# A change to a kernel

A Trainium2 kernel in raw Bass. Each change is traced through the code before it is run; then its result is given, and at the end why.

## The inputs

From the reference program:

~~~python
D_MODEL = 1024
BATCH = 1
SEQ = 512
DEPTH = 1
DEC_BATCH = 8
DEC_SEQ = 8
PAST_LEN = 1024
PAGE_SIZE = 128
HEAD_DIM = 64
N_HEADS = D_MODEL // (2 * HEAD_DIM)
N_KV_HEADS = N_HEADS // 2
KV_GROUP = N_HEADS // N_KV_HEADS
ATTN_WIDTH = N_HEADS * HEAD_DIM
KV_WIDTH = N_KV_HEADS * HEAD_DIM
N_IDX_HEADS = 8
IDX_DIM = 64
TOPK_MAX = 256
Q_BLOCK = 128
ROPE_THETA = 10000.0
POOL_WINDOWS = (2, 4, 8, 16)
N_POOL_GROUPS = len(POOL_WINDOWS)
POOL_WIDTH = D_MODEL // 2
POOL_GROUP = POOL_WIDTH // N_POOL_GROUPS
POOL_HIST = max(POOL_WINDOWS) - 1
N_GROUPS = 4
EXPERTS_PER_GROUP = 8
N_EXPERTS = N_GROUPS * EXPERTS_PER_GROUP
TOP_K = 2
D_EXPERT = D_MODEL // 2
MOE_BLOCK = 128
RMS_EPS = 1e-6
SEGMENTS = (ATTN_WIDTH, KV_WIDTH, KV_WIDTH, N_IDX_HEADS * IDX_DIM, IDX_DIM, N_IDX_HEADS,
            POOL_WIDTH, D_MODEL, D_MODEL)
PROJ_WIDTH = sum(SEGMENTS)
kernel_name = 'dsa_pool_gated_hmoe_step'
~~~

The reference program's inputs, by name, type and shape:

~~~text
x_prompt: float32 [1, 512, 1024]
x_sample: float32 [8, 8, 1024]
cache_k: float32 [1, 80, 128, 4, 64]
cache_v: float32 [1, 80, 128, 4, 64]
cache_idx_k: float32 [1, 80, 128, 64]
state_pool: float32 [1, 8, 15, 512]
page_table: int32 [8, 8]
attn_norm_g: float32 [1, 1024]
w_in: float32 [1, 1024, 4168]
w_pool: float32 [1, 4, 128, 128]
pool_scale: float32 [1, 512]
w_branch_attn: float32 [1, 512, 1024]
w_branch_pool: float32 [1, 512, 1024]
w_out: float32 [1, 1024, 1024]
ffn_norm_g: float32 [1, 1024]
w_router_group: float32 [1, 1024, 4]
b_router_group: float32 [1, 4]
w_router_expert: float32 [1, 1024, 32]
b_router_expert: float32 [1, 32]
w_exp_gate: float32 [1, 32, 1024, 512]
w_exp_up: float32 [1, 32, 1024, 512]
w_exp_down: float32 [1, 32, 512, 1024]
final_norm_g: float32 [1024]
~~~

## The kernel

This version passes the check below. Parts that the changes do not touch are left out, as marked.

~~~python
import numpy as np
from contextlib import ExitStack
import concourse.bass as bass
from concourse import mybir
F32 = mybir.dt.float32
BF16 = mybir.dt.bfloat16
I32 = mybir.dt.int32
ALU = mybir.AluOpType
ACT = mybir.ActivationFunctionType
AX = mybir.AxisListType.X
P = 128
D = 1024
KD = D // P
SEQ, DB, DS = 512, 8, 8
NS = DB * DS
NT = SEQ + NS
PAST, PAGE = 1024, 128
NPAGE = PAST // PAGE
NPHYS = DB * NPAGE * 5 // 4
LS = PAST + DS
HD, NH, NKV, NI = 64, 8, 4, 8
HALF = HD // 2
TILES = 5
PT_TILES = SEQ // P
SEL_P = min(256, SEQ // 4)
SEL_S = min(256, LS // 4)
WINDOWS = (2, 4, 8, 16)
NG = len(WINDOWS)
HIST = max(WINDOWS) - 1
UW = D // 2
EG, EPG = 4, 8
NE = EG * EPG
DE = D // 2
KE = DE // P
CAP = 64
MAXB = -(-NT // CAP)
NB = MAXB - 1
FIRST = NE * CAP
SLOTS = NE * CAP * MAXB
ABSENT = 1 << 16
NEG = 1e30
LOW = -3e38
SCALE = HD ** -0.5
EPS = 1e-6
C_Q, C_K, C_QI, C_KI, C_U, C_GA, C_GB = 0, 512, 1024, 1536, 1608, 2120, 3144
KIW = HD + NI
QIW = NI * HD + KIW
QIH = QIW // 2
HN = NT // 2
def rows_of(i):
    return P if i < PT_TILES else NS
def split_rows(i, n):
    return rows_of(i) == 64 and n == 512
def constants():
# ... lines 55 to 93 left out
    parts["iota"] = np.tile(np.arange(max(NE, CAP)), (P, 1))
    parts["base"] = np.tile(np.arange(NE) * CAP, (P, 1))
    parts["jump"] = np.tile(FIRST - CAP + np.arange(NE) * (NB - 1) * CAP, (P, 1))
# ... lines 97 to 102 left out
    where, at = {}, 0
# ... lines 104 to 107 left out
def program(nc, consts, where, x_prompt, x_sample, cache_k, cache_v, cache_idx_k, state_pool, page_table,
# ... lines 109 to 115 left out
    def token_rows(prompt, sample, tail):
        p = prompt[0, 0].rearrange(f"s {tail} -> s ({tail})") if " " in tail else prompt[0, 0]
        s = sample[0].rearrange(f"b s {tail} -> (b s) ({tail})")
        return [p[i * P:(i + 1) * P, :] for i in range(PT_TILES)] + [s]
# ... lines 120 to 122 left out
    GR = P // NPAGE
    RP = PAGE // GR
# ... lines 125 to 129 left out
    with ctx:
        AW = 53200
        arena = ctx.enter_context(nc.sbuf_tensor("arena", [P, AW], F32))
        psum = ctx.enter_context(nc.psum_tensor("psum", [P, 8 * 512], F32))
        sems = {}
        def sem(name):
            sems[name] = ctx.enter_context(nc.semaphore(name))
            return sems[name]
        def at(off, *dims, rows=P):
            n = int(np.prod(dims))
            assert off + n <= AW, (off, dims)
            v = arena[0:rows, off:off + n]
            if len(dims) == 2:
                return v.rearrange("p (a b) -> p a b", b=dims[1])
            if len(dims) == 3:
                return v.rearrange("p (a b c) -> p a b c", b=dims[1], c=dims[2])
            return v
        def const(name, rows=P):
            o, n = where[name]
            return arena[0:rows, o:o + n]
        def bank(b, n=512, rows=slice(0, P), at0=0):
            return psum[rows, b * 512 + at0:b * 512 + at0 + n]
        cst_w = sum(n for _, n in where.values())
        XNT = 4160
        ATT = XNT + KD * NT
        POT = ATT + 4 * NT
        RING = max(POT + 4 * NT, ATT + KD * QIW)
        SLOT = KD * 512
        SMALL = RING + 2 * SLOT
# ... lines 159 to 184 left out
        KIR = o
# ... lines 186 to 189 left out
        MP = o
# ... lines 191 to 193 left out
        QZ = o
# ... lines 195 to 197 left out
        ZA = o
# ... lines 199 to 205 left out
        ZB = o
        o = ZA
        KT1 = QZ + 4 * NT
        PR = KT1 + 2 * LS
# ... lines 210 to 238 left out
        BANDS, GAR = where["bandcur"][0], KIR + 2048
# ... lines 240 to 250 left out
        SG = o
# ... lines 252 to 255 left out
        XR = o
        resid = at(o, TILES, D); o += TILES * D
        g2row = at(o, D); o += D
        fgrow = at(o, D); o += D
        wr = at(o, KD, P); o += KD * P
        assert o - XR == KE * D + KD * DE
        wd2, wg3 = at(XR, KE, D), at(XR + KE * D, KD, DE)
        rbias = at(o, EG + NE); o += EG + NE
        lg = at(o, TILES, EG + NE); o += TILES * (EG + NE)
        RT = o
        t32 = [at(o + j * 160, TILES, NE) for j in range(6)]; o += 960
        gmax, least, top1, top2, vdf, vex, gw, s1, s2, w1, w2, w_lo, w_hi, r1, r2 = (at(o + j * TILES, TILES) for j in range(15)); o += 15 * TILES
        ghot, gsh, gex = (at(o + j * TILES * EG, TILES, EG) for j in range(3)); o += 3 * TILES * EG
        ab = at(o, 80).bitcast(BF16).rearrange("p (t e) -> p t e", e=NE); o += 80
        dest = arena[:, o:o + 2 * TILES].bitcast(I32).rearrange("p (k t) -> p k t", t=TILES); o += 2 * TILES
        toki = arena[:, o:o + TILES].bitcast(I32); o += TILES
        flag = arena[:, o:o + 1].bitcast(I32); o += 1
        assert o <= AW, o
        W1 = SMALL - 12288
        assert W1 - D >= XNT + 4096 and SG + 128 + 5 * D <= GAR
        wg2 = at(XNT, KD, DE)
# ... lines 277 to 289 left out
        yo = [at(W1 - D + s * 512, 512) for s in range(2)]
# ... lines 291 to 304 left out
        YZ = (SLOTS - FIRST) // (8 * P)
        yg = [[at(W0 + (TILES * k + i) * D, D) for k in range(2)] for i in range(TILES)]
        yout = [at(W1 + i * D, D) for i in range(TILES)]
        xn2_d = nc.dram_tensor("xn2_d", (2 * NT, D // 2), F32, kind="Internal").ap()
        h_d = nc.dram_tensor("h_d", (NT, D), F32, kind="Internal").ap()
        tab_d = nc.dram_tensor("tab_d", (SLOTS, 1), I32, kind="Internal").ap()
        y_d = nc.dram_tensor("y_d", (SLOTS, D), F32, kind="Internal").ap()
# ... lines 312 to 318 left out
        S = {n: sem(n) for n in ("""
# ... lines 320 to 330 left out
        s_y = [sem(f"y_rows_in{i}") for i in range(TILES)]
        s_res = sem("resid_in")
# ... lines 333 to 338 left out
        M = [{n: sem(f"{n}{s}") for n in
# ... lines 340 to 342 left out
        RING_LOADS = [w_in_v[:, :, c:c + 512] for c in (C_Q, C_K, C_U)]
# ... lines 344 to 347 left out
        R_Q, R_KV, R_U, R_GATES, R_OUT = 0, 1, 2, 3, 9
        ring_total = [0, 0]
        RING_AT = []
# ... lines 351 to 353 left out
        RING_USED = [(S["jp"], v) for v in (10, 15, 20)] + [(S["g_done"], v) for v in (8, 16, 24, 32, 48, 64)]
        PRE, SAMPLE_G = 6, 22
        EARLY = SAMPLE_G + DB
        assert PRE <= 8 and EARLY <= 32 and EARLY - 16 <= 2 * len(gb_raw)
        QI_ORDER = [1, 2, 3, 4]
        QI_BANK = {1: 2, 2: 6, 3: 2, 4: 2}
        JOBS = [("qi", i) for i in QI_ORDER] + [("q", i) for i in range(TILES)] + [("k", i) for i in range(TILES)]
        T_JOB = [2, 4, 6, 8] + list(range(17, 27))
        T0 = T_JOB[-1]
        stored = {s: 0 for s in range(2)}
        STORED_AT = []
# ... lines 365 to 368 left out
        def stores_done(eng):
            eng.wait_ge(S["ki_out"], 16 * TILES)
            eng.wait_ge(S["v_out"], 16 * TILES)
            eng.wait_ge(S["u_out"], 32)
            for s in range(2):
                eng.wait_ge(s_rs[s], stored[s])
        block = ctx.enter_context(nc.Block())
        @block.sync
        def _(sp):
# ... lines 378 to 404 left out
            sp.dma_start(y_d[0:FIRST, :].rearrange("(p r) (h n) -> p (r h) n", p=P, h=2),
                         zrow.unsqueeze(1).to_broadcast([P, 2 * FIRST // P, 512])).then_inc(S["fill_out"], 16)
            for n in range(2, 4):
                load_ring(n)
            sp.wait_ge(S["je"], 15)
            sp.wait_ge(S["tp"], T_JOB[-1])
            for s in range(2):
                sp.wait_ge(s_rs[s], stored[s])
            sp.wait_ge(S["ki_out"], 16 * TILES)
            for b in range(DB):
# ... lines 415 to 421 left out
            for i in range(TILES):
                sp.dma_start(resid[0:rows_of(i), i, :], x_rows[i]).then_inc(s_res, 16)
            with nc.allow_non_contiguous_dma(reason="router weights and rows for all partitions"):
                sp.dma_start(g2row, ffn_norm_g.to_broadcast([P, D])).then_inc(S["late_in"], 16)
# ... lines 426 to 433 left out
            def flat(t):
                return t.rearrange("p k n -> p (k n)")
            def by_half(t):
                return t.rearrange("p (q t) n -> p q (t n)", q=2)
            def load_expert(i, s, first=False, gate=True, up=True):
                e = 2 * i + s
                m = M[s]
                if up and not first:
                    sp.wait_ge(m["gu_done"], i)
                if gate:
                    sp.dma_start(flat(wg[s]), g_v[bass.ds(e, 1), :, :].squeeze(0)).then_inc(m["wg_in"], 16)
                if up:
                    sp.dma_start(flat(wu[s]), u_v[bass.ds(e, 1), :, :].squeeze(0)).then_inc(m["wu_in"], 16)
                if not first:
                    sp.wait_ge(m["y_done"], i)
                sp.dma_start(by_half(wd[s]), d_v[bass.ds(e, 1), :, :].squeeze(0)).then_inc(m["wd_in"], 16)
            load_expert(0, 0, first=True)
            load_ring(8)
# ... lines 452 to 457 left out
            for i in range(TILES):
                r = rows_of(i)
                sp.wait_ge(S["h_add"], i + 1)
                sp.dma_start(h_d[i * P:i * P + r, :], resid[0:r, i, :]).then_inc(S["fill_out"], 16)
            sp.wait_ge(S["h_done"], TILES)
            sp.dma_start(flat(wu[1]), u_v[1]).then_inc(M[1]["wu_in"], 16)
# ... lines 464 to 479 left out
            sp.dma_start(flat(wu[0]), u_v[4]).then_inc(M[0]["wu_in"], 16)
            sp.wait_ge(M[0]["y_done"], 1)
            sp.wait_ge(M[0]["wd_in"], 32)
            sp.dma_start(by_half(wd[0]), d_v[4]).then_inc(M[0]["wd_in"], 16)
# ... lines 484 to 486 left out
            sp.dma_start(flat(wg[1]), g_v[5]).then_inc(M[1]["wg_in"], 16)
            sp.wait_ge(M[1]["y_done"], 1)
            sp.dma_start(by_half(wd[1]), d_v[3]).then_inc(M[1]["wd_in"], 16)
            load_expert(2, 1, gate=False)
# ... lines 491 to 493 left out
            for s in range(2):
# ... lines 495 to 498 left out
                for half, names in enumerate((("part_in", "part_in"), ("wg_in", "wu_in"))):
                    ks = slice(4 * half, 4 * half + 4)
                    for w, v, name in zip((wg[s], wu[s]), (g_v, u_v), names):
                        sp.dma_start(flat(w[:, ks, :]), v[NE - 2 + s, :, 4 * half * DE:4 * (half + 1) * DE]).then_inc((m if half else S)[name], 16)
                sp.wait_ge(m["y_done"], NE // 2 - 1)
                sp.dma_start(by_half(wd[s]), d_v[NE - 2 + s]).then_inc(m["wd_in"], 16)
            sp.wait_ge(s_res, 16 * TILES)
            for i in range(TILES):
                r = rows_of(i)
                sp.dma_start(resid[0:r, i, :], h_d[i * P:i * P + r, :]).then_inc(s_res, 16)
            sp.dma_start(fgrow, final_norm_g.unsqueeze(0).to_broadcast([P, D])).then_inc(s_res, 16)
            sp.wait_ge(S["flag_ready"], 1)
            over = sp.value_load(flag[0:1, 0:1], min_val=0, max_val=NT)
            with sp.If(over > CAP):
                with sp.Fori(0, NE) as e:
                    sp.wait_ge(OV["y_done"], e * NB + N0)
                    sp.dma_start(flat(wg[0]), g_v[bass.ds(e, 1), :, :].squeeze(0)).then_inc(OV["wg_in"], 16)
                    sp.dma_start(flat(wu[0]), u_v[bass.ds(e, 1), :, :].squeeze(0)).then_inc(OV["wu_in"], 16)
                    sp.dma_start(by_half(wd[0]), d_v[bass.ds(e, 1), :, :].squeeze(0)).then_inc(OV["wd_in"], 16)
            with sp.Else():
                sp.nop()
            for i in range(TILES):
                sp.wait_ge(S["fin_ready"], i + 1)
                sp.dma_start(y_rows[i], yout[i][0:rows_of(i), :]).then_inc(S["y_out"], 16)
# ... lines 523 to 526 left out
        def _(pe):
            jn, tn = [0], [0]
            def j_bank():
                if jn[0] >= 2:
                    pe.wait_ge(S["je"], jn[0] - 1)
                jn[0] += 1
                return 2 + (jn[0] - 1) % 2
            def t_bank():
                if tn[0] >= 2:
                    pe.wait_ge(S["te"], tn[0] - 1)
                tn[0] += 1
                return (tn[0] - 1) % 2
# ... lines 539 to 552 left out
            def ring_ready(n):
                pe.wait_ge(s_ring[n % 2], RING_AT[n])
            def qi_product(i):
                r = rows_of(i)
                pe.wait_ge(S["xn_ready"], 2 * (i + 1))
                b = QI_BANK[i]
                for k in range(KD):
                    lhs = xnT[:, k, i * P:i * P + r]
                    for half in range(2):
                        out = bank(b, QIH, slice(64 * half, 64 * half + 64)) if r == 64 else bank(b + half, QIH)
                        last = pe.matmul(out, lhs, wqi[:, k, QIH * half:QIH * half + QIH], start=(k == 0), stop=(k == KD - 1))
                last.then_inc(S["jp"], 1)
            def turn_x(i):
                r = rows_of(i)
                pe.wait_ge(S["dg_ready"], i + 1)
                for half in range(2):
                    g = 2 * i + half
                    if g >= 2:
                        pe.wait_ge(S["xn_ready"], g - 1)
                    for k in range(4):
                        kk = 4 * half + k
                        last = pe.matmul(bank(g % 2, r, at0=k * P), xin[i][0:r, kk * P:(kk + 1) * P], diag[i % 2][0:r, 0:r], start=True, stop=True)
                    last.then_inc(S["xt_done"], 1)
# ... lines 576 to 591 left out
            def turn(job, n_blocks, rows, width):
                pe.wait_ge(S["rope_done"], job + 1)
                b = t_bank()
                for k in range(n_blocks):
                    last = pe.transpose(bank(b, rows, at0=k * width), roped[job % 2][0:rows, k * P:(k + 1) * P], ident[0:rows, 0:rows])
                last.then_inc(S["tp"], 1)
            def turn_keys(*tiles):
                pe.wait_ge(S["ki_roped"], tiles[-1] + 1)
                b = t_bank()
                for n, i in enumerate(tiles):
                    last = pe.transpose(bank(b, P, at0=n * P), kir[:, i, :], ident)
                last.then_inc(S["tp"], 1)
            def index_prompt(j):
                i = QI_ORDER[j]
                L = P * (i + 1)
# ... lines 607 to 644 left out
            def turn_pages(bp):
                for b2 in range(2):
                    b = t_bank()
                    for rr in range(4):
                        last = pe.transpose(bank(b, P, at0=rr * P), idxk[:, 2 * bp + b2, rr * P:(rr + 1) * P], ident)
                    last.then_inc(S["tp"], 1)
# ... lines 651 to 711 left out
            U = len(units)
            pe.wait_ge(S["te"], tn[0])
            t0 = tn[0]
            def gate_part(n, k0, k1):
                slot, m, hh = R_GATES + n // 8, n % 8 // 2, n % 2
                if k0 == 0:
                    if n % 8 == 0:
                        ring_ready(slot)
                    if n >= 2:
                        pe.wait_ge(S["raw_ev"], n - 1 if n <= SAMPLE_G else n)
                for k in range(k0, k1):
                    last = pe.matmul(bank(2 + n % 2 if n < SAMPLE_G else 2, HN), ring[slot % 2][:, k, m * P:(m + 1) * P],
                                     xnT[:, k, HN * hh:HN * hh + HN], start=(k == 0), stop=(k == KD - 1))
                if k1 == KD:
                    last.then_inc(S["g_done"], 1)
# ... lines 727 to 825 left out
            def g_bank():
                n = len(evs)
                if n >= 4:
                    name, v = evs[n - 4]
                    pe.wait_ge(S[name], v)
                return 4 + n % 4
            def g_evac(name):
                counts[name] += 1
                evs.append((name, counts[name]))
# ... lines 835 to 871 left out
            def turn_2(i):
                r = rows_of(i)
                pe.wait_ge(S["h_add"], i + 1)
                for half in range(2):
                    g = 2 * i + half
                    if g >= 2:
                        pe.wait_ge(S["x2e"], g - 1)
                    for k in range(4):
                        kk = 4 * half + k
                        last = pe.transpose(bank(g % 2, r, at0=k * P), resid[0:r, i, kk * P:(kk + 1) * P], ident[0:r, 0:r])
                    last.then_inc(S["x2t"], 1)
            def route(i):
                r = rows_of(i)
                pe.wait_ge(S["x2e"], 2 * i + 2)
                if i >= 2:
                    pe.wait_ge(S["r_add"], i - 1)
                for k in range(KD):
                    last = pe.matmul(bank(2 + i % 2, P, slice(0, r)), xn2T[i % 2][:, k, 0:r], wr[:, k, :], start=(k == 0), stop=(k == KD - 1))
                last.then_inc(S["r_done"], 1)
# ... lines 891 to 920 left out
            def turn_x(m, s, n):
                pe.wait_ge(m["xg_in"], 16 * (n + 1))
                pe.sem_inc(S["passed"], 1)
                for t in range(KD // 2):
                    last = pe.transpose(bank(0, P, at0=t * P), xg[s][:, t:KD // 2 * (P - 1) + t + 1:KD // 2], ident)
                last.then_inc(m["xt_done"], 1)
# ... lines 927 to 942 left out
            def turn_h(m, s, n):
                pe.wait_ge(m["h_ready"], n + 1)
                pe.sem_inc(S["passed"], 1)
                for t in range(KE // 2):
                    last = pe.transpose(bank(1, P, at0=t * P), hb[s][:, t:KE // 2 * (P - 1) + t + 1:KE // 2], ident)
                last.then_inc(m["ht_done"], 1)
            def down(m, s, n, w=None):
                w = wd[s] if w is None else w
                pe.wait_ge(m["ht_ev"], n + 1)
                for k in range(KE):
                    for half in range(2):
                        last = pe.matmul(bank(4 + s, 512, slice(64 * half, 64 * half + 64)), hT[s][:, k % 2, CAP * (k // 2):CAP * (k // 2) + CAP],
                                         w[:, k, 512 * half:512 * half + 512],
                                         start=(k == 0), stop=(k == KE - 1))
                last.then_inc(m["y_done"], 1)
            def expert_pair(i, last_pair=False):
                for s in range(2):
                    m = M[s]
                    halves = last_pair
                    if halves:
                        pe.wait_ge(S["part_in"], 48 + 32 * s)
                    else:
                        pe.wait_ge(m["wg_in"], 16 * (i + 1))
                        pe.wait_ge(m["wu_in"], 16 * (i + 1))
                    e = 2 * i + s if isinstance(i, int) else None
                    if e == 2:
                        pe.wait_ge(S["part_in"], 16)
                    gate, up = {2: (wg2, wu2), 3: (wg3, (wu[1][:, 0:4, :], wu[1][:, 4:8, :]))}.get(e, (None, None))
                    gate_up(m, s, i, gate, up, halves)
                    if not (last_pair and s == 1):
                        turn_x(M[1 - s], 1 - s, i + s)
                    turn_h(m, s, i)
                    pe.wait_ge(m["wd_in"], 16 * (i + 1))
                    down(m, s, i, wd2 if e == 2 else None)
# ... lines 977 to 999 left out
        def _(act):
            tn = [0]
            def turned(*copies):
                tn[0] += 1
                act.wait_ge(S["tp"], tn[0])
                b = (tn[0] - 1) % 2
                for out, src in copies:
                    last = act.copy(out, src(b))
                last.then_inc(S["te"], 1)
# ... lines 1009 to 1053 left out
            for j in range(3):
# ... lines 1055 to 1065 left out
                L = P * (QI_ORDER[j] + 1)
# ... lines 1067 to 1091 left out
            def q_turned(i):
                if i < PT_TILES:
                    turned((qT[:, :, i * P:(i + 1) * P], lambda b: bank(b).rearrange("p (k t) -> p k t", t=P)))
                else:
                    copies = []
                    for pr in range(2):
                        for g in range(2):
                            out = qs[64 * g:64 * g + 64, :, pr, 16 * g:16 * g + 16].rearrange("p b (j q) -> p b j q", q=DS)
                            copies.append((out, lambda b, g=g, pr=pr: bank(b, 512, slice(64 * g, 64 * g + 64)).rearrange(
                                "p (h b q) -> p b h q", b=DB, q=DS)[:, :, 4 * pr + 2 * g:4 * pr + 2 * g + 2, :]))
                    turned(*copies)
# ... lines 1103 to 1107 left out
            def k_turned(i):
                r = rows_of(i)
                turned((kT[:, :, i * P:i * P + r], lambda b: bank(b, 2 * P).rearrange("p (k t) -> p k t", t=P)[:, :, 0:r]))
# ... lines 1111 to 1116 left out
            for i in range(TILES):
# ... lines 1118 to 1120 left out
                if split_rows(i, 512):
                    act.copy(unat[0:r, i, 0:256], bank(b, 256, slice(0, r)))
                    act.copy(unat[0:r, i, 256:512], bank(b, 256, slice(r, 2 * r))).then_inc(S["je"], 1)
                else:
                    act.copy(unat[0:r, i, :], bank(b, 512, slice(0, r))).then_inc(S["je"], 1)
                if i == 0:
                    k_turned(PT_TILES)
            for i in range(TILES):
                r = rows_of(i)
                act.wait_ge(S["dt_done"], i + 1)
                act.copy(dT[:, :, i * P:i * P + r], bank(4 + i % 2).rearrange("p (g t) -> p g t", t=P)[:, :, 0:r]).then_inc(S["dt_ev"], 1)
            for g in range(NG):
                act.wait_ge(S["po_done"], g + 1)
                act.activation(poT[:, g, 0:SEQ], bank(6 + g % 2), ACT.Copy, scale=pscale[:, g:g + 1])
                act.activation(poT[:, g, SEQ:NT], bank(4 + g % 2, NS), ACT.Copy, scale=pscale[:, g:g + 1]).then_inc(S["po_ev"], 1)
            for n in range(PRE):
                act.wait_ge(S["g_done"], n + 1)
                act.copy(sgA[n // 2][:, HN * (n % 2):HN * (n % 2) + HN], bank(2 + n % 2, HN)).then_inc(S["raw_ev"], 1)
            units = [(i, k) for i in range(PT_TILES) for k in range(NH // 2)]
            U = len(units)
            for u in range(U + 2):
                if u < U:
                    L = P * (units[u][0] + 1)
# ... lines 1144 to 1155 left out
                if u >= 2:
                    i, k = units[u - 2]
                    act.wait_ge(S["pv_done"], u - 1)
                    act.copy(attnT[:, k, i * P:(i + 1) * P], bank(6 + (u - 2) % 2, P)).then_inc(S["ot_ev"], 1)
            act.wait_ge(S["pv_done"], U)
            for bp in range(DB // 2):
# ... lines 1162 to 1189 left out
            for i in range(TILES):
                r = rows_of(i)
                act.wait_ge(S["h_add"], i + 1)
                if i >= 2:
                    act.wait_ge(S["xn2_r"], i - 1)
                act.activation(xs2[i % 2][0:r, :], resid[0:r, i, :], ACT.Square, accum_out=ss2[0:r, i:i + 1]).then_inc(S["sq2"], 1)
                act.wait_ge(S["sq2"], i + 1)
                act.activation(rt2[0:r, i:i + 1], ss2[0:r, i:i + 1], ACT.Sqrt, bias=eps[0:r], scale=1.0 / D).then_inc(S["rt2"], 1)
                act.wait_ge(S["rs2"], i + 1)
                act.activation(xs2[i % 2][0:r, :], resid[0:r, i, :], ACT.Copy, scale=rstd2[0:r, i:i + 1]).then_inc(S["xs2_r"], 1)
            for n, (src, dst) in enumerate(((gsh, gex), (vdf, vex))):
                act.wait_ge(S["gexp_in"], n + 1)
                act.activation(dst, src, ACT.Exp).then_inc(S["gexp_out"], 1)
            def take_x(m, s, n):
                act.wait_ge(m["xt_done"], n + 1)
                act.copy(xT[s].rearrange("p k t -> p (k t)"), bank(0)).then_inc(m["xt_ev"], 1)
            def silu(m, s, n):
                act.wait_ge(m["gu_done"], n + 1)
                act.activation(sg[s], bank(2 + s, DE // 2), ACT.Silu).then_inc(m["silu"], 1)
            def take_h(m, s, n):
                act.wait_ge(m["ht_done"], n + 1)
                act.copy(hT[s].rearrange("p k t -> p (k t)"), bank(1, KE * CAP)).then_inc(m["ht_ev"], 1)
            def expert_pair(i, last_pair=False):
                for s in range(2):
                    silu(M[s], s, i)
                    if not (last_pair and s == 1):
                        take_x(M[1 - s], 1 - s, i + s)
                    take_h(M[s], s, i)
            take_x(M[0], 0, 0)
            expert_pair(0)
            with act.Fori(1, NE // 2 - 1) as i:
                expert_pair(i)
            expert_pair(NE // 2 - 1, True)
            act.wait_ge(S["flag_ready"], 1)
            over = act.value_load(flag[0:1, 0:1], min_val=0, max_val=NT)
            with act.If(over > CAP):
                with act.Fori(0, NE) as e:
                    with act.Fori(0, NB) as b:
                        n = e * NB + b + N0
                        take_x(OV, 0, n)
                        silu(OV, 0, n)
                        take_h(OV, 0, n)
            with act.Else():
                act.nop()
            act.activation(warm, eps, ACT.Sqrt)
            for i in range(TILES):
                r = rows_of(i)
                act.wait_ge(S["y_comb"], i + 1)
                if i >= 2:
                    act.wait_ge(S["sq3"], i - 1)
                b = (4 + 2 * (i % 2)) * 512
                act.activation(psum[0:r, b:b + D], resid[0:r, i, :], ACT.Square, accum_out=ss3[0:r, i:i + 1]).then_inc(S["sq3"], 1)
                act.wait_ge(S["sq3"], i + 1)
                act.activation(rt3[0:r, i:i + 1], ss3[0:r, i:i + 1], ACT.Sqrt, bias=eps[0:r], scale=1.0 / D).then_inc(S["rt3"], 1)
        @block.vector
        def _(dve):
            chain = [0]
            def link(ins):
                chain[0] += 1
                ins.then_inc(S["dvc"], 1)
                dve.wait_ge(S["dvc"], chain[0])
# ... lines 1251 to 1259 left out
            def scaled_ident(i):
                dve.wait_ge(S["rt_done"], i + 1)
                link(dve.reciprocal(rstd1[:, i:i + 1], rt1[:, i:i + 1]))
                if i >= 2:
                    dve.wait_ge(S["xt_done"], 2 * (i - 1))
                dve.tensor_scalar(diag[i % 2], ident, rstd1[:, i:i + 1], None, ALU.mult).then_inc(S["dg_ready"], 1)
# ... lines 1266 to 1277 left out
            for j in range(3):
                i = QI_ORDER[j]
                L = P * (i + 1)
# ... lines 1281 to 1309 left out
            for i in range(1, PT_TILES):
                if i == 1:
                    dve.wait_ge(S["acc_done"], 3 * NI)
                L = P * (i + 1)
# ... lines 1314 to 1317 left out
            def sample_mask(g):
                link(dve.tensor_scalar(msk[:, 0:PAST].rearrange("q (r p) -> q r p", p=P), g[:, 0:PAST].rearrange("q (p r) -> q r p", r=RP),
                                       -1.0, NEG, ALU.add, ALU.mult))
                dve.tensor_scalar(msk[:, PAST:LS], g[:, PAST:LS], -1.0, NEG, ALU.add, ALU.mult).then_inc(S["mask_s"], 1)
            select(sc_s, LS, SEL_S, NS, sample_mask)
            units = [(i, k) for i in range(PT_TILES) for k in range(NH // 2)]
            U = len(units)
            def take_gate(n):
                m, cols_h = n % 8 // 2, slice(HN * (n % 2), HN * (n % 2) + HN)
                if n == 8:
                    dve.wait_ge(S["rope_done"], len(JOBS))
                    for s in range(2):
                        dve.wait_ge(s_rs[s], stored[s])
                dve.wait_ge(S["g_done"], n + 1)
                dst = sgA[4 * (n // 8) + m] if n < 16 else gb_raw[(n - 16) // 2]
                dve.tensor_copy(dst[:, cols_h], bank(2 + n % 2 if n < SAMPLE_G else 2, HN)).then_inc(S["raw_ev"], 1)
            for u in range(U + 1):
                if u < U:
                    i = units[u][0]
                    L = P * (i + 1)
# ... lines 1338 to 1347 left out
                if u:
                    v = u - 1
                    L = P * (units[v][0] + 1)
# ... lines 1351 to 1392 left out
            def add_residual(i):
                r = rows_of(i)
                dve.wait_ge(S["h_done"], i + 1)
                b = (4 + 2 * (i % 2)) * 512
                if i == PT_TILES:
                    dve.tensor_tensor(resid[0:r, i, 0:512], bank(4, 512, slice(0, r)), resid[0:r, i, 0:512], ALU.add)
                    dve.tensor_tensor(resid[0:r, i, 512:D], bank(4, 512, slice(r, 2 * r)), resid[0:r, i, 512:D], ALU.add).then_inc(S["h_add"], 1)
                else:
                    dve.tensor_tensor(resid[0:r, i, :], psum[0:r, b:b + D], resid[0:r, i, :], ALU.add).then_inc(S["h_add"], 1)
            def take_turned(i):
                r = rows_of(i)
                for half in range(2):
                    g = 2 * i + half
                    dve.wait_ge(S["x2t"], g + 1)
                    if i >= 2:
                        dve.wait_ge(S["r_done"], i - 1)
                    dve.tensor_tensor(xn2T[i % 2][:, 4 * half:4 * half + 4, 0:r], bank(g % 2).rearrange("p (k t) -> p k t", t=P)[:, :, 0:r],
                                      gain2[:, 4 * half:4 * half + 4].unsqueeze(2).to_broadcast([P, 4, r]), ALU.mult).then_inc(S["x2e"], 1)
                dve.wait_ge(S["rt2"], i + 1)
                dve.reciprocal(rstd2[0:r, i:i + 1], rt2[0:r, i:i + 1]).then_inc(S["rs2"], 1)
            def take_logits(i):
                r = rows_of(i)
                dve.wait_ge(S["rs2"], i + 1)
                dve.wait_ge(S["r_done"], i + 1)
                dve.scalar_tensor_tensor(lg[0:r, i, :], bank(2 + i % 2, EG + NE, slice(0, r)), rstd2[0:r, i:i + 1], rbias[0:r, :],
                                         ALU.mult, ALU.add).then_inc(S["r_add"], 1)
            dve.tensor_copy(trib, const("tri"))
            dve.memset(oneb, 1.0).then_inc(S["tri_ready"], 1)
            dve.tensor_copy(toki, const("tok")).then_inc(S["tri_ready"], 1)
            dve.wait_ge(s_res, 16 * TILES)
            dve.wait_ge(S["late_in"], 80)
            add_residual(0)
# ... lines 1425 to 1436 left out
            def first_of(v, n, top, hot, a, b):
                def over(x):
                    return x.unsqueeze(2).to_broadcast([P, TILES, n])
                link(dve.tensor_reduce(top, v, AX, ALU.max))
                link(dve.tensor_tensor(a, v, over(top), ALU.is_equal))
                link(dve.scalar_tensor_tensor(b, a, -64.0, iota[:, 0:n].unsqueeze(1).to_broadcast([P, TILES, n]), ALU.mult, ALU.add))
                link(dve.tensor_reduce(least, b, AX, ALU.min))
                link(dve.tensor_tensor(hot, b, over(least), ALU.is_equal))
            gl, el = lg[:, :, 0:EG], lg[:, :, EG:]
            first_of(gl, EG, gmax, ghot, t32[0][:, :, 0:EG], t32[1][:, :, 0:EG])
            dve.tensor_tensor(gsh, gl, gmax.unsqueeze(2).to_broadcast([P, TILES, EG]), ALU.subtract).then_inc(S["gexp_in"], 1)
            link(dve.tensor_scalar(ghot, ghot, NEG, -NEG, ALU.mult, ALU.add))
            link(dve.tensor_tensor(t32[2].rearrange("p t (g e) -> p t g e", e=EPG), el.rearrange("p t (g e) -> p t g e", e=EPG),
# ... lines 1450 to 1452 left out
            first_of(t32[2], NE, top2, t32[4], t32[0], t32[1])
            dve.tensor_tensor(vdf, top2, top1, ALU.subtract).then_inc(S["gexp_in"], 1)
            link(dve.tensor_tensor(t32[0], t32[3], t32[4], ALU.add))
            dve.tensor_tensor(ab, t32[0], const("valid").unsqueeze(2).to_broadcast([P, TILES, NE]), ALU.mult).then_inc(S["a_ready"], 1)
# ... lines 1457 to 1485 left out
            dve.tensor_tensor(dest[:, 0, :], s1, s2, ALU.min)
            dve.tensor_tensor(dest[:, 1, :], s1, s2, ALU.max).then_inc(S["dest_ready"], 1)
            link(dve.tensor_reduce(least[:, 0:1], bank(4, NE, at0=TILES * NE), AX, ALU.max))
            dve.tensor_copy(flag, least[:, 0:1]).then_inc(S["flag_ready"], 1)
            dve.wait_ge(S["gexp_out"], 2)
            link(dve.tensor_reduce(gw, gex, AX, ALU.add))
            link(dve.tensor_scalar(gmax, vex, 1.0, None, ALU.add))
            link(dve.tensor_tensor(gw, gw, gmax, ALU.mult))
            link(dve.reciprocal(w1, gw))
            link(dve.tensor_tensor(w2, w1, vex, ALU.mult))
            link(dve.tensor_tensor(top1, s1, s2, ALU.is_lt))
            link(dve.tensor_scalar(top2, top1, -1.0, 1.0, ALU.mult, ALU.add))
            for w, first, second in ((w_lo, top1, top2), (w_hi, top2, top1)):
                link(dve.tensor_tensor(gw, w1, first, ALU.mult))
                link(dve.tensor_tensor(gmax, w2, second, ALU.mult))
                link(dve.tensor_tensor(w, gw, gmax, ALU.add))
            def expert(m, s, n, stored=None):
                dve.wait_ge(m["silu"], n + 1)
                dve.tensor_tensor(hb[s], sg[s], bank(2 + s, DE // 2, at0=DE // 2), ALU.mult).then_inc(m["h_ready"], 1)
                dve.wait_ge(m["y_done"], n + 1)
                if stored is not None:
                    dve.wait_ge(m["y_st"], stored)
                dve.tensor_copy(yo[s], bank(4 + s)).then_inc(m["y_ev"], 1)
            for s in range(2):
                expert(M[s], s, 0)
            with dve.Fori(1, NE // 2) as i:
                for s in range(2):
                    expert(M[s], s, i, 16 * i)
            dve.wait_ge(S["flag_ready"], 1)
            over = dve.value_load(flag[0:1, 0:1], min_val=0, max_val=NT)
            with dve.If(over > CAP):
                with dve.Fori(N0, N0 + NE * NB) as n:
                    expert(OV, 0, n, 32 * n - 16 * N0)
            with dve.Else():
                dve.nop()
            dve.wait_ge(s_res, 16 * (2 * TILES + 1))
            def add_expert(i, k, w):
                r = rows_of(i)
                dve.wait_ge(s_y[i], 16 * (k + 1))
                return dve.scalar_tensor_tensor(resid[0:r, i, :], yg[i][k][0:r, :], w[0:r, i:i + 1], resid[0:r, i, :], ALU.mult, ALU.add)
            def final(i):
                r = rows_of(i)
                dve.wait_ge(S["rt3"], i + 1)
                dve.reciprocal(rstd3[0:r, i:i + 1], rt3[0:r, i:i + 1]).then_inc(S["rs3"], 1)
                dve.wait_ge(S["rs3"], i + 1)
                dve.scalar_tensor_tensor(yout[i][0:r, :], resid[0:r, i, :], rstd3[0:r, i:i + 1], fgrow[0:r, :], ALU.mult, ALU.mult).then_inc(S["fin_ready"], 1)
            for i in range(TILES):
                last = add_expert(i, 0, w_lo)
            link(last)
            for i in range(TILES):
                add_expert(i, 1, w_hi).then_inc(S["y_comb"], 1)
                if i:
                    final(i - 1)
            final(TILES - 1)
        @block.gpsimd
        def _(pool):
            chain = [0]
            def link(ins):
                chain[0] += 1
                ins.then_inc(S["plc"], 1)
                pool.wait_ge(S["plc"], chain[0])
            def gather(out, src, index, done):
                pool.indirect_dma_start(out, None, src, bass.IndirectOffsetOnAxis(ap=index, axis=0)).then_inc(done, 16)
            def gather_x(s, done):
                pool.indirect_dma_start(xg[s], None, xn2_d, bass.IndirectOffsetOnAxis(ap=sidx[s], axis=0),
                                        bounds_check=2 * NT - 1, oob_is_err=False).then_inc(done, 16)
            def scatter_y(s, done):
                pool.indirect_dma_start(y_halves, bass.IndirectOffsetOnAxis(ap=syid[s], axis=0), yo[s], None,
                                        bounds_check=2 * FIRST - 1, oob_is_err=False).then_inc(done, 16)
            pool.memset(zrow, 0.0)
            pool.memset(work[:, 0:SLOTS // P], 1.0).then_inc(S["zero_w"], 1)
# ... lines 1557 to 1559 left out
            def rotate(src, i, heads):
                r = rows_of(i)
                x = src.rearrange("p (h a c) -> p h a c", a=2, c=HALF)
                a = rtmp[0][0:r, 0:heads * HD].rearrange("p (h a c) -> p h a c", a=2, c=HALF)
                b = rtmp[1][0:r, 0:heads * HD].rearrange("p (h a c) -> p h a c", a=2, c=HALF)
                full = [r, heads, HALF]
                def t(name):
                    return tab3[name][0:r, i, :].unsqueeze(1).to_broadcast(full)
                for half in range(2):
                    pool.tensor_tensor(a[:, :, half, :], x[:, :, half, :], t("cos"), ALU.mult)
                pool.tensor_tensor(b[:, :, 0, :], x[:, :, 1, :], t("nsin"), ALU.mult)
                link(pool.tensor_tensor(b[:, :, 1, :], x[:, :, 0, :], t("sin"), ALU.mult))
            def heads_of(t, r, n):
                return t[0:r, 0:n * HD].rearrange("p (h c) -> p h c", c=HD)
            def key_out(i, h):
                r = rows_of(i)
                c = slice(h * HD, h * HD + HD)
                for d in range(2):
                    last = pool.tensor_tensor(kir[0:r, i, HD * d:HD * d + HD], rtmp[0][0:r, c], rtmp[1][0:r, c], ALU.add)
                last.then_inc(S["ki_roped"], 1)
            def store_key(i):
                pool.wait_ge(S["ki_roped"], i + 1)
                pool.dma_start(ni_rows[i], kir[0:rows_of(i), i, 0:HD]).then_inc(S["ki_out"], 16)
# ... lines 1583 to 1671 left out
            with pool.Fori(1, NE // 2) as i:
                for s in range(2):
                    pool.wait_ge(M[s]["xt_done"], i)
                    pool.tensor_copy(sidx[s], rowx[:, bass.ds(2 * i + s, 1)]).then_inc(S["sidx_set"], 1)
                    pool.wait_ge(S["sidx_set"], 4 * i + 2 * s - 3)
                    pool.sem_inc(S["passed"], 1)
                    gather_x(s, M[s]["xg_in"])
                    pool.wait_ge(M[s]["y_ev"], i)
                    pool.sem_inc(S["passed"], 1)
                    pool.tensor_copy(syid[s], rowy[:, bass.ds(2 * i + s - 2, 1)]).then_inc(S["sidx_set"], 1)
                    pool.wait_ge(S["sidx_set"], 4 * i + 2 * s - 2)
                    pool.sem_inc(S["passed"], 1)
                    scatter_y(s, M[s]["y_st"])
            for s in range(2):
                pool.wait_ge(M[s]["y_ev"], NE // 2)
                pool.tensor_copy(syid[s], rowy[:, NE - 2 + s:NE - 1 + s]).then_inc(S["sidx_set"], 1)
                pool.wait_ge(S["sidx_set"], 2 * NE - 3 + s)
                scatter_y(s, M[s]["y_st"])
            pool.wait_ge(S["dest_ready"], 1)
            pool.wait_ge(S["flag_ready"], 1)
            over = pool.value_load(flag[0:1, 0:1], min_val=0, max_val=NT)
            def combine(k, rows):
                for i in range(TILES):
                    r = rows_of(i)
                    if k:
                        pool.wait_ge(s_y[i], 16)
                    gather(yg[i][k][0:r, :], rows, dest[0:r, k, i:i + 1], s_y[i])
            with pool.If(over > CAP):
                for s in range(2):
                    pool.wait_ge(M[s]["y_st"], 16 * (NE // 2))
                    pool.wait_ge(M[s]["y_done"], NE // 2)
                pool.wait_ge(S["zero_st"], 16)
                pool.wait_ge(S["tri_ready"], 2)
                for i in range(TILES):
                    r = rows_of(i)
                    for k in range(2):
                        pool.indirect_dma_start(tab_d, bass.IndirectOffsetOnAxis(ap=dest[0:r, k, i:i + 1], axis=0),
                                                toki[0:r, i:i + 1], None).then_inc(S["sc_st"], 16)
                pool.wait_ge(S["sc_st"], 16 * 2 * TILES)
                pool.memset(zeros, 0.0).then_inc(S["zero_w"], 1)
                pool.wait_ge(S["zero_w"], 2)
# ... lines 1713 to 1716 left out
                with pool.Fori(0, NE) as e:
                    with pool.Fori(0, NB) as b:
                        n = e * NB + b
                        pool.wait_ge(OV["xt_done"], n + N0)
                        for half in range(2):
                            pool.dma_start(oslot[CAP * half:CAP * half + CAP, :], tab_d[bass.ds(n * CAP + FIRST, CAP), :]).then_inc(S["sidx_in"], 16)
                        pool.wait_ge(S["sidx_in"], 32 * n + 32)
                        pool.sem_inc(S["passed"], 1)
                        pool.tensor_scalar(orow, oslot, float(ABSENT), 2.0, ALU.min, ALU.mult).then_inc(S["sidx_set"], 1)
                        pool.wait_ge(S["sidx_set"], 2 * NE - 1 + 2 * n)
                        pool.sem_inc(S["passed"], 1)
                        pool.tensor_scalar(sidx[0], orow, const("half"), None, ALU.add).then_inc(S["sidx_set"], 1)
                        pool.wait_ge(S["sidx_set"], 2 * NE + 2 * n)
                        pool.sem_inc(S["passed"], 1)
                        gather_x(0, OV["xg_in"])
                        pool.wait_ge(OV["y_ev"], n + N0 + 1)
                        pool.sem_inc(S["passed"], 1)
                        rows = y_d[bass.ds(n * CAP + FIRST, CAP), :]
                        for half in range(2):
                            pool.dma_start(rows[:, 512 * half:512 * half + 512], yo[0][64 * half:64 * half + 64, :]).then_inc(OV["y_st"], 16)
                pool.wait_ge(OV["y_st"], 32 * (N0 + NE * NB) - 16 * N0)
                combine(0, y_d)
                combine(1, y_d)
            with pool.Else():
                pool.wait_ge(M[0]["y_st"], 16 * (NE // 2))
                pool.wait_ge(M[1]["y_st"], 16 * (NE // 2 - 1))
                combine(0, y_d[0:FIRST - CAP, :])
                pool.wait_ge(M[1]["y_st"], 16 * (NE // 2))
                combine(1, y_d[0:FIRST, :])
INS = ("x_prompt", "x_sample", "cache_k", "cache_v", "cache_idx_k", "state_pool", "page_table", "attn_norm_g",
       "w_in", "w_pool", "pool_scale", "w_branch_attn", "w_branch_pool", "w_out", "ffn_norm_g", "w_router_group",
       "b_router_group", "w_router_expert", "b_router_expert", "w_exp_gate", "w_exp_up", "w_exp_down", "final_norm_g")
OUTS = ((1, SEQ, D), (DB, DS, D), (1, 1, SEQ, NKV, HD), (1, 1, SEQ, NKV, HD), (1, 1, SEQ, HD), (1, 1, HIST, UW),
        (1, DB, DS, NKV, HD), (1, DB, DS, NKV, HD), (1, DB, DS, HD), (1, DB, HIST, UW))
def kernel(**inputs):
    import concourse.bacc as bacc
    from concourse.bass_utils import run_bass_kernel_spmd
    nc = bacc.Bacc("TRN2", target_bir_lowering=False, num_devices=1)
# ... lines 1755 to 1758 left out
    ins = [nc.dram_tensor(n, a.shape, mybir.dt.from_np(a.dtype), kind="ExternalInput").ap() for n, a in arrays.items()]
    outs = [nc.dram_tensor(f"out_{i}", s, F32, kind="ExternalOutput").ap() for i, s in enumerate(OUTS)]
# ... lines 1761 to 1764 left out
~~~

## The check

Each version is built for the chip and then run in the instruction-level simulator with its race detector on. The run must end, and the outputs must be finite and agree with the reference within bounds. A version can fail by a data race, a semaphore race, a deadlock, NaN or inf, wrong values, a read of memory that it has not written, or a refusal by the build. The simulator fills memory that was never written with NaN and refuses most reads of bytes that still belong to an earlier tile.

## Change 1, to the kernel above

~~~diff
--- before.py
+++ after.py
@@ -264,7 +264,7 @@
         lg = at(o, TILES, EG + NE); o += TILES * (EG + NE)
         RT = o
         t32 = [at(o + j * 160, TILES, NE) for j in range(6)]; o += 960
-        gmax, least, top1, top2, vdf, vex, gw, s1, s2, w1, w2, w_lo, w_hi, r1, r2 = (at(o + j * TILES, TILES) for j in range(15)); o += 15 * TILES
+        gmax, least, top1, top2, vdf, vex, gw, s1, s2, w1, w2, w_lo, w_hi, r1, r2, w_early, w_late = (at(o + j * TILES, TILES) for j in range(17)); o += 17 * TILES
         ghot, gsh, gex = (at(o + j * TILES * EG, TILES, EG) for j in range(3)); o += 3 * TILES * EG
         ab = at(o, 80).bitcast(BF16).rearrange("p (t e) -> p t e", e=NE); o += 80
         dest = arena[:, o:o + 2 * TILES].bitcast(I32).rearrange("p (k t) -> p k t", t=TILES); o += 2 * TILES
@@ -510,6 +510,7 @@
             sp.wait_ge(S["flag_ready"], 1)
             over = sp.value_load(flag[0:1, 0:1], min_val=0, max_val=NT)
             with sp.If(over > CAP):
+                sp.wait_ge(S["y_comb"], TILES)
                 with sp.Fori(0, NE) as e:
                     sp.wait_ge(OV["y_done"], e * NB + N0)
                     sp.dma_start(flat(wg[0]), g_v[bass.ds(e, 1), :, :].squeeze(0)).then_inc(OV["wg_in"], 16)
@@ -1220,6 +1221,9 @@
             with act.Fori(1, NE // 2 - 1) as i:
                 expert_pair(i)
             expert_pair(NE // 2 - 1, True)
+            act.wait_ge(M[1]["y_done"], NE // 2)
+            act.wait_ge(M[1]["y_st"], 16 * (NE // 2 - 1))
+            act.copy(yo[1], bank(5)).then_inc(M[1]["y_ev"], 1)
             act.wait_ge(S["flag_ready"], 1)
             over = act.value_load(flag[0:1, 0:1], min_val=0, max_val=NT)
             with act.If(over > CAP):
@@ -1234,7 +1238,7 @@
             act.activation(warm, eps, ACT.Sqrt)
             for i in range(TILES):
                 r = rows_of(i)
-                act.wait_ge(S["y_comb"], i + 1)
+                act.wait_ge(S["y_comb"], TILES + i + 1)
                 if i >= 2:
                     act.wait_ge(S["sq3"], i - 1)
                 b = (4 + 2 * (i % 2)) * 512
@@ -1499,30 +1503,44 @@
                 link(dve.tensor_tensor(gw, w1, first, ALU.mult))
                 link(dve.tensor_tensor(gmax, w2, second, ALU.mult))
                 link(dve.tensor_tensor(w, gw, gmax, ALU.add))
-            def expert(m, s, n, stored=None):
+            link(dve.tensor_tensor(gw, s1, s2, ALU.min))
+            link(dve.scalar_tensor_tensor(w_early, gw, FIRST - CAP - 0.5, w_lo, ALU.is_lt, ALU.mult))
+            link(dve.tensor_tensor(w_late, w_lo, w_early, ALU.subtract))
+            def expert_h(m, s, n):
                 dve.wait_ge(m["silu"], n + 1)
                 dve.tensor_tensor(hb[s], sg[s], bank(2 + s, DE // 2, at0=DE // 2), ALU.mult).then_inc(m["h_ready"], 1)
+            def expert(m, s, n, stored=None):
+                expert_h(m, s, n)
                 dve.wait_ge(m["y_done"], n + 1)
                 if stored is not None:
                     dve.wait_ge(m["y_st"], stored)
                 dve.tensor_copy(yo[s], bank(4 + s)).then_inc(m["y_ev"], 1)
+            def add_rows(i, k, w):
+                r = rows_of(i)
+                return dve.scalar_tensor_tensor(resid[0:r, i, :], yg[i][k][0:r, :], w[0:r, i:i + 1], resid[0:r, i, :], ALU.mult, ALU.add)
             for s in range(2):
                 expert(M[s], s, 0)
-            with dve.Fori(1, NE // 2) as i:
+            with dve.Fori(1, NE // 2 - 1) as i:
                 for s in range(2):
                     expert(M[s], s, i, 16 * i)
+            expert(M[0], 0, NE // 2 - 1, 16 * (NE // 2 - 1))
+            expert_h(M[1], 1, NE // 2 - 1)
+            dve.wait_ge(s_res, 16 * (2 * TILES + 1))
+            for i in range(TILES):
+                dve.wait_ge(s_y[i], 16)
+                add_rows(i, 0, w_early).then_inc(S["y_comb"], 1)
+            dve.wait_ge(S["y_comb"], TILES)
             dve.wait_ge(S["flag_ready"], 1)
             over = dve.value_load(flag[0:1, 0:1], min_val=0, max_val=NT)
             with dve.If(over > CAP):
                 with dve.Fori(N0, N0 + NE * NB) as n:
                     expert(OV, 0, n, 32 * n - 16 * N0)
+                dve.wait_ge(S["sc_st"], 16 * 3 * TILES)
+                for i in range(TILES):
+                    last = add_rows(i, 0, w_late)
+                link(last)
             with dve.Else():
                 dve.nop()
-            dve.wait_ge(s_res, 16 * (2 * TILES + 1))
-            def add_expert(i, k, w):
-                r = rows_of(i)
-                dve.wait_ge(s_y[i], 16 * (k + 1))
-                return dve.scalar_tensor_tensor(resid[0:r, i, :], yg[i][k][0:r, :], w[0:r, i:i + 1], resid[0:r, i, :], ALU.mult, ALU.add)
             def final(i):
                 r = rows_of(i)
                 dve.wait_ge(S["rt3"], i + 1)
@@ -1530,10 +1548,8 @@
                 dve.wait_ge(S["rs3"], i + 1)
                 dve.scalar_tensor_tensor(yout[i][0:r, :], resid[0:r, i, :], rstd3[0:r, i:i + 1], fgrow[0:r, :], ALU.mult, ALU.mult).then_inc(S["fin_ready"], 1)
             for i in range(TILES):
-                last = add_expert(i, 0, w_lo)
-            link(last)
-            for i in range(TILES):
-                add_expert(i, 1, w_hi).then_inc(S["y_comb"], 1)
+                dve.wait_ge(s_y[i], 32)
+                add_rows(i, 1, w_hi).then_inc(S["y_comb"], 1)
                 if i:
                     final(i - 1)
             final(TILES - 1)
@@ -1682,20 +1698,32 @@
                     pool.wait_ge(S["sidx_set"], 4 * i + 2 * s - 2)
                     pool.sem_inc(S["passed"], 1)
                     scatter_y(s, M[s]["y_st"])
-            for s in range(2):
-                pool.wait_ge(M[s]["y_ev"], NE // 2)
+            def rows_last(s):
+                pool.wait_ge(M[s]["y_st"], 16 * (NE // 2 - 1))
                 pool.tensor_copy(syid[s], rowy[:, NE - 2 + s:NE - 1 + s]).then_inc(S["sidx_set"], 1)
                 pool.wait_ge(S["sidx_set"], 2 * NE - 3 + s)
+            def store_last(s):
+                pool.wait_ge(M[s]["y_ev"], NE // 2)
                 scatter_y(s, M[s]["y_st"])
+            rows_last(0)
+            store_last(0)
+            rows_last(1)
             pool.wait_ge(S["dest_ready"], 1)
+            pool.wait_ge(M[0]["y_st"], 16 * (NE // 2))
+            pool.wait_ge(M[1]["y_st"], 16 * (NE // 2 - 1))
+            for i in range(TILES):
+                r = rows_of(i)
+                pool.indirect_dma_start(yg[i][0][0:r, :], None, y_d[0:FIRST - CAP, :], bass.IndirectOffsetOnAxis(ap=dest[0:r, 0, i:i + 1], axis=0),
+                                        bounds_check=FIRST - CAP - 1, oob_is_err=False).then_inc(s_y[i], 16)
+            store_last(1)
             pool.wait_ge(S["flag_ready"], 1)
             over = pool.value_load(flag[0:1, 0:1], min_val=0, max_val=NT)
-            def combine(k, rows):
+            def combine(k, rows, done):
                 for i in range(TILES):
                     r = rows_of(i)
                     if k:
                         pool.wait_ge(s_y[i], 16)
-                    gather(yg[i][k][0:r, :], rows, dest[0:r, k, i:i + 1], s_y[i])
+                    gather(yg[i][k][0:r, :], rows, dest[0:r, k, i:i + 1], done[i])
             with pool.If(over > CAP):
                 for s in range(2):
                     pool.wait_ge(M[s]["y_st"], 16 * (NE // 2))
@@ -1735,14 +1763,12 @@
                         for half in range(2):
                             pool.dma_start(rows[:, 512 * half:512 * half + 512], yo[0][64 * half:64 * half + 64, :]).then_inc(OV["y_st"], 16)
                 pool.wait_ge(OV["y_st"], 32 * (N0 + NE * NB) - 16 * N0)
-                combine(0, y_d)
-                combine(1, y_d)
+                pool.wait_ge(S["y_comb"], TILES)
+                combine(0, y_d, [S["sc_st"]] * TILES)
+                combine(1, y_d, s_y)
             with pool.Else():
-                pool.wait_ge(M[0]["y_st"], 16 * (NE // 2))
-                pool.wait_ge(M[1]["y_st"], 16 * (NE // 2 - 1))
-                combine(0, y_d[0:FIRST - CAP, :])
                 pool.wait_ge(M[1]["y_st"], 16 * (NE // 2))
-                combine(1, y_d[0:FIRST, :])
+                combine(1, y_d[0:FIRST, :], s_y)
 INS = ("x_prompt", "x_sample", "cache_k", "cache_v", "cache_idx_k", "state_pool", "page_table", "attn_norm_g",
        "w_in", "w_pool", "pool_scale", "w_branch_attn", "w_branch_pool", "w_out", "ffn_norm_g", "w_router_group",
        "b_router_group", "w_router_expert", "b_router_expert", "w_exp_gate", "w_exp_up", "w_exp_down", "final_norm_g")
~~~

### Trace

1. The hunks, in order:
- Arena: `w_early` and `w_late` are added, so 15 small tiles become 17 (10 more words per partition). `ghot`, `ab`, `dest`, `toki` and `flag` shift.
- SP: in the overflow branch it waits `y_comb >= 5` before reloading slot 0 weights.
- ACT: after the last pair it copies bank 5 to `yo[1]` and increments `M[1]["y_ev"]`. The final waits become 5+i+1.
- DVE: two new weights, `expert_h`, loop 1..14, a peeled pair 15, early adds into `resid`, and late adds under overflow.
- Pool: the last stores are split. A bounded early gather into `yg[i][0]` sits between them. `combine` takes a semaphore list.

2. Space. The growth is 40 bytes per partition. The offset at XR depends on omitted lines, so no total can be formed; the printed `assert o <= AW` guards it. The tiles before `w_early` keep their addresses. The later ones shift under their own names, in code that takes views from `o`.

3. New weights. Each operation in the `w_lo`/`w_hi` loop is linked, the last read of `gw` included, so `min(s1, s2)` may overwrite it. `s1` and `s2` are still intact, because `top1` compared them and nothing printed writes them afterward. FIRST = 32*64 = 2048 and FIRST-CAP = 1984. The test is min < 1983.5, which matches `bounds_check=FIRST - CAP - 1` = 1983 exactly for integer slots. Then `w_late = w_lo - w_early` is either 0 or `w_lo`. All three operations are linked, and all operands are fp32 in SBUF with 5 columns.

4. DVE peeling. The original loop ran i=1..15; it now runs 1..14. First trip: `stored` is 16. Middle trip i=7: 112. Last trip i=14: 224. The peeled slot 0 has n=15 and waits silu 16, y_done 16 and y_st 240, the same numbers as before. `expert_h(M[1], 1, 15)` waits silu 16 and raises h_ready to 16, which lets PE do `turn_h` and `down` into bank 5.

5. ACT copy. Does every wait get met? ACT's last `take_h` raises ht_ev to 16, PE then raises `M[1]["y_done"]` to 16, and Pool's loop at i=15 stores expert 29, so y_st reaches 15*16 = 240. The loop body needs only y_ev 15, from DVE's i=14 trip. No cycle appears. `bank(5)` and `yo[1]` are both 128x512 fp32. PE has completed bank 5 by y_done 16, and scatter 15 has finished reading `yo[1]` by y_st 240.

6. Two producers now raise `M[1]["y_ev"]`: DVE 15 times and ACT once. Can ACT's increment meet Pool's wait for 15? ACT requires y_st 240, which Pool issues only after y_ev 15. The fifteenth increment is thus ordered before ACT's, and Pool's wait for 16 needs all of them.

7. Pool's last stores. `rows_last(0)` waits y_st 240 before rewriting `syid[0]`, so the previous scatter has finished with its index. Its sidx_set target is 61, and `rows_last(1)` has 62; increments keep their old order. `store_last(1)` waits y_ev 16 and uses `syid[1]`, prepared under the completed wait for 62.

8. The early gather now starts before expert 31 finishes. Previously Pool's program order passed `M[1]["y_ev"] >= 16` first, so a dependency has really been removed. Does `yg[i][0]` overlay weights that expert 31 still reads? It occupies W0 .. W0+5120 words, and all of `yg` is 10240. A slot of `wg`, `wu` and `wd` is 3*4096 = 12288 words, and `yout` sits at W1. The names and sizes put `yg` in slot 0, but the definitions of W0 and of the weight tiles lie in omitted lines. Expert 30's use of slot 0 ends at y_done 16, before `M[0]["y_st"]` reaches 256. Slot 1 is W1 = 21632-12288 = 9344, with `yo` just below.

9. DRAM source of that gather. Rows 0..1983 belong to experts 0..30. y_st 256 on M[0] covers the evens through 30, and 240 on M[1] covers the odds through 29. The scatter of expert 31 touches rows 1984..2047, outside the gathered view. The full completion counts are waited for, which is what the Trainium skill's page on DMA requires of dependent DMAs. Without overflow the smaller of two distinct experts is at most 30, so no index is skipped.

10. With overflow, an index above 1983 is skipped and `yg` keeps its old bytes. Could 0 times those bytes be NaN? Under step 8's placement these are slot 0 weights, last loaded for expert 30, hence finite. The product is 0, and the row is added later with `w_late`.

11. Early adds. `s_res` 176 = 16*11 comes from SP's five first loads of `resid`, its five reloads and `fgrow`, issued before SP waits for the flag. Each `s_y[i]` reaches 16 from the early gather. Five increments bring `y_comb` to 5, and DVE waits for that value before touching `resid` again, closing the same-engine read-after-write. ACT's first final wait is 6, so it cannot pass on early adds.

12. Overflow branch. SP's loads into `wg[0]` and `wu[0]` could overwrite `yg` under DVE; `sp.wait_ge(S["y_comb"], TILES)` closes that. The `zeros` tile is defined in omitted lines, and its memset has no `y_comb` wait. The old SP reload of slot 0 was not ordered after it either, which suggests it is outside slot 0, but it is not shown. After the OV work Pool waits y_comb 5, then gathers onto `sc_st`: 160 + 80 = 240, exactly DVE's `16 * 3 * TILES`. `combine(1)` takes each `s_y[i]` from a waited 16 to 32. The late adds go to `resid` and end in `link(last)`.

13. That link sits inside `dve.If` and advances the Python `chain` even when Else executes. Would a later wait be too high? No `link` follows it: `final` uses rs3, and the last adds use `s_y` and `y_comb`. No stale target remains.

14. Final adds. In Else, `combine(1)` waits `M[1]["y_st"]` 256 and `s_y[i]` 16, then raises it to 32. DVE waits 32 for each tile and raises `y_comb` to 6..10. ACT waits 6..10. ACT's Square writes banks 4 and 5 only after the bank 4 copy, and after its own bank 5 copy has led through y_ev, the last scatter and `s_y` 32. Slot 1 is also free for `yout` by then.

15. Weighing: no race, count mismatch or cycle stands on the printed lines. The riskiest new access is the early gather into `yg[i][0]` beside expert 31. `pool.wait_ge(M[0]["y_st"], 16 * (NE // 2))` closes it for slot 0, with the placement in omitted lines as the remaining doubt. The overflow branch adds a smaller one. The forecast is a pass.

Verdict before the run: it passes the check (chance of passing: 84 in 100).

### Result

The version passed the check.

## Why change 1 passed

A near version failed with a data race:

~~~text
RaceCondition: Single-core race (core 0)
READ(arena) without proper synchronization with prior op WRITE(arena) that updates resid_in to 96, but this READ only waited on resid_in >= 80. The prior op is SDMA packets on HWDGE queue of SP (qSPDynamicHW) engines 0,1,2,3,4,5,6,7,8,9,10,11,12,13,14,15 (#156 on engine 0).
Prior Instruction I-219 :  SP DMACopy wait:S[resid_in]>=80 out=[dt.float32@arena_set+42192:[[53200, 128], [1, 1024]]] in=[dt.float32@h_d_set:[[1024, 128], [1, 1024]]] queue=qSPDynamicHW mode=Copy oob_is_err=True cce_op=AluOpType.bypass single_packet=False ant_dge_precooked=True  update:S[resid_in]+=16
[cut]
~~~

From that version to this one:

~~~diff
--- before.py
+++ after.py
@@ -1526,4 +1526,5 @@
             expert(M[0], 0, NE // 2 - 1, 16 * (NE // 2 - 1))
             expert_h(M[1], 1, NE // 2 - 1)
+            dve.wait_ge(s_res, 16 * (2 * TILES + 1))
             for i in range(TILES):
                 dve.wait_ge(s_y[i], 16)
@@ -1541,5 +1542,4 @@
             with dve.Else():
                 dve.nop()
-            dve.wait_ge(s_res, 16 * (2 * TILES + 1))
             def final(i):
                 r = rows_of(i)
~~~

The change moves the first read of `resid` ahead of the overflow branch. At that point the bytes are not safe by default: `wd2, wg3 = at(XR, KE, D), ...` lies over `resid` (8192 words from XR), so SP must reload tiles from `h_d`. Those DMAs run on their own queue. `resid_in` reaches 80 from the first five loads, 160 after five reloads and 176 with `fgrow`. `dve.wait_ge(s_res, 16 * (2 * TILES + 1))` waits for 176, and in this version it stands before `add_rows(i, 0, w_early)`.

In the near version that line still stood after the `If`/`Else`, below the early adds. Their own wait was on `s_y[i]`, which says nothing about the reload, and the last printed DVE wait on `s_res` before them was `dve.wait_ge(s_res, 16 * TILES)`, for 80. The message fits: the write I-219 takes `resid_in` to 96, the first reload, while the read had waited only for 80. It does not name the reader; that is likely the early add of tile 0. The kernel before the change held the wait ahead of its first `add_expert`, so there the line protected the same reads.

The rule comes from the message and the Trainium skill's page on DMA: data has landed only once the full completion increment has arrived. Before that the add may use old weight bytes, or its result may be overwritten by the reload (effect not run).

On a chip. No chip run of this version is shown, and a pass in the simulator leaves that open.

The trace in hindsight. The forecast was right. Step 11 bore on it: under the early adds it counted `s_res` to 176 = 16*11; the wait for that count stands before them here and below them in the near version. Step 15 ranked the gather into `yg[i][0]` as riskier; the near run failed at `resid` instead. Recounted: W1 = 9344, early `y_comb` 5, `sidx_set` 61 and 62, `sc_st` 160 + 80 = 240. Step 8 inferred the place of `yg` from names and sizes, step 12 guessed where `zeros` lies, and step 10 leans on step 8. The pass settles the gather's placement for the checker on the branch that ran; whether the overflow branch ran is not shown.

To carry over. When an accumulation is moved earlier than a wait that guarded its in-place operand, count every DMA reload of that operand and check that the full-count wait moves ahead of the new first read; a wait on the other operand's semaphore does not cover it unless what raises that semaphore is ordered after the reloads.
